# A change to a kernel

A Trainium2 kernel in raw Bass. Each change is traced through the code before it is run; then its result is given, and at the end why.

## The inputs

From the reference program:

~~~python
D_MODEL = 1024
BATCH = 1
SEQ = 256
DEPTH = 1
N_META = 16
EPS = 1e-6
BLOCK = 128
D_RNN = D_MODEL
RG_BLOCKS = 8
RG_BS = D_RNN // RG_BLOCKS
CONV_W = 4
RG_C = 8.0
MLA_HEADS = 16
Q_LORA = 384
KV_LORA = 256
QK_NOPE = 64
QK_ROPE = 32
V_DIM = 64
ROPE_BASE = 10000.0
PEER_HEADS = 8
PEER_NKEYS = 128
PEER_EXPERTS = PEER_NKEYS * PEER_NKEYS
PEER_QDIM = 256
PEER_TOPK = 16
IN_SIZES = (D_RNN, D_RNN, Q_LORA, KV_LORA, QK_ROPE, D_MODEL, D_MODEL)
IN_SPLITS = tuple(int(s) for s in np.cumsum(IN_SIZES)[:-1])
D_IN = int(sum(IN_SIZES))
DEPTH_2 = 2
N_A_LAYERS = DEPTH_2 // 2
N_B_LAYERS = DEPTH_2 - N_A_LAYERS
D_FF = ((8 * D_MODEL // 3) + 127) // 128 * 128
CONV_WIDTH = 31
HEAD_DIM = 128
N_HEADS = D_MODEL // HEAD_DIM
MOBA_BLOCK = 256
MOBA_TOPK = 3
Q_CHUNK = 32
RMS_EPS = 1e-6
LN_EPS = 1e-5
MACARON_WEIGHT = 0.5
NEG_INF = -1e30
_drawn_inputs = setup_inputs
def setup_inputs(seed=0):
    out = dict(first_inputs(seed))
    for name, value in second_inputs(seed + 1).items():
        if name != "x":
            out[name + "_2"] = value
    return out
def setup_inputs(seed=0):
    import zlib
    import numpy as np
    out = dict(_drawn_inputs(seed))
    spreads = {}
    factors = {'norm1_g': 3.36,
     'rg_ba': 8.0,
     'rg_bx': 6.246,
     'q_norm_g': 6.457,
     'kv_norm_g': 6.664,
     'final_g': 4.05,
     'ffn_norm_post_2': 3.606,
     'mix_norm_pre_2': 3.025,
     'mix_norm_post_2': 2.845,
     'conv_ln_b_2': 2.671,
     'kv_norm_2': 4.657,
     'norm2_g': 5.156,
     'conv_b_in_2': 4.89,
     'conv_b_dw_2': 3.556}
    for name, (base, spread) in spreads.items():
        noise = np.random.default_rng([zlib.crc32(name.encode()), seed]).standard_normal(out[name].shape)
        drawn = base * np.exp(spread * noise) if base else spread * noise
        out[name] = __import__('jax').numpy.asarray(drawn.astype(out[name].dtype))
    for name, factor in factors.items():
        out[name] = (out[name] * factor).astype(out[name].dtype)
    return out
~~~

## The kernel

This version passes the check below. Parts that the changes do not touch are left out, as marked.

~~~python
from contextlib import ExitStack
import numpy as np
import concourse.bass as bass
from concourse import mybir
F32 = mybir.dt.float32
F32R = mybir.dt.float32r
BF16 = mybir.dt.bfloat16
U32 = mybir.dt.uint32
ALU = mybir.AluOpType
ACT = mybir.ActivationFunctionType
AX = mybir.AxisListType.X
P = 128
D = 1024
DT = D // P
META = 16
SEQ = 256
T = META + SEQ
# ... lines 18 to 22 left out
PH, NK, TOPK = 8, 128, 16
FF = 2816
MT = FF // P
# ... lines 26 to 29 left out
RING = 3
AHEAD = 2
# ... lines 32 to 41 left out
STAGES = [("xr", 8), ("ckv", 2), ("kr", 1), ("cq", 3), ("gr", 8), ("grnn", 8), ("uq", 6), ("uk", 2),
# ... lines 43 to 45 left out
BASE = {}
_at = 0
for _name, _n in STAGES:
    BASE[_name] = _at
    _at += _n
NCHUNK = _at
COUNT = dict(STAGES)
LAG = 5
QO = []
# ... lines 55 to 57 left out
QO_AT = {_of: BASE["qo"] + _n for _n, _of in enumerate(QO)}
def build(nc, stream, vecs, rows_in, taps_in, rgw, h0_in, tokens_in, keys_in, rope_in, mask_in, dist_in, iota_in, ident_in,
          out):
    ctx = ExitStack()
    with ctx:
        def sb(name, shape, dt=F32):
            return ctx.enter_context(nc.sbuf_tensor(name, shape, dt))
        sems = {}
        def sem(name):
            if name not in sems:
                sems[name] = ctx.enter_context(nc.semaphore(name))
            return sems[name]
# ... lines 70 to 72 left out
        XH = sb("XH", [P, DT * T], F32R)
        XL = sb("XL", [P, DT * T], F32R)
# ... lines 75 to 88 left out
        out_ss, out_root, out_inv = tiny[:, 52:56], tiny[:, 56:58], tiny[:, 58:60]
        in_ss, in_root_, in_inv = tiny[:, 32:36], tiny[:, 36:38], tiny[:, 38:40]
        acc = [ctx.enter_context(nc.psum_tensor(f"acc{i}", [P, 512], F32)) for i in range(RING)]
        sums = ctx.enter_context(nc.psum_tensor("sums", [P, 512], F32))
        wide = ctx.enter_context(nc.psum_tensor("wide", [P, 4, 512], F32))
        def xt(x, n, nt=DT):
            return x[:, 0:nt * n].rearrange("p (t n) -> p t n", n=n)
        def ar(at, n, nt):
            return arena[:, at:at + nt * n].rearrange("p (t n) -> p t n", n=n)
        htok = res[:, :].rearrange("p (t n) -> p t n", n=D)
        rg = res[:, :].rearrange("p (g t n) -> p g t n", g=2, n=P)
        W = DT * T
# ... lines 101 to 125 left out
        XN = NK * SEQ - W
        assert o <= SQ
        sq = lambda n, nt=DT: ar(SQ, n, nt)
        xn = lambda n, nt=DT: ar(XN, n, nt)
# ... lines 130 to 164 left out
        parts_of = ar(XN, SEQ, 4)
        def doubled(n, g):
            at = 8448 + n * 2 * U if n < 4 else 11776
            return arena[:, at + g * U:at + (g + 1) * U]
        def conv_bank(q):
            return acc[(GO["cin"] + 16 + q) % RING]
# ... lines 171 to 177 stand in the diff
        rows_of = [zone[:, 0:D]] + [arena[:, at:at + D] for at in ROW_AT[1:]]
        bias = arena[:, 3072:3072 + D]
        bias_rest = arena[:, 26624:26624 + D]
        bias_parts = arena[:, 10752:11264].bitcast(BF16)
        pick = arena[:, 12352:12416].bitcast(BF16)
        iota = arena[:, pt_at:pt_at + NK]
# ... lines 184 to 190 left out
        def score_bank(h):
            return sums[:, :] if h == 0 else wide[:, h % 2, :]
# ... lines 193 to 214 left out
        def norm(name, src, nt, n, gain, goff, hi, lo):
            q = N()
            q.src, q.nt, q.n, q.gain, q.goff, q.hi, q.lo = src, nt, n, gain, goff, hi, lo
            q.tiles, q.index, q.splits = totals["tiles"], totals["norms"], totals["splits"]
# ... lines 219 to 224 left out
        def xsplit(name, nt, n, made=None, view=None):
            q = N()
            q.nt, q.n, q.splits = nt, n, totals["splits"]
            if made is None:
# ... lines 229 to 236 left out
        XHS, XLS = xt(XH, SEQ), xt(XL, SEQ)
# ... lines 238 to 247 left out
        ENDS = ["wout", "v", "ffn0", "cout", "ffn1", "ffn2", "qo", "ffn3"]
        WEIGHT = [1.0, 1.0, 0.5, 1.0, 0.5, 0.5, 1.0, 0.5]
        NEXT = ["n2", "pre0", "mixpre0", "pre1", "pre2", "kv2", "pre3", None]
        SPLIT = dict(n2=0, pre0=1, mixpre0=2, pre1=3, pre2=4, kv2=5, mixpre1=6, pre3=7)
        GAIN = dict(n2=("norm2", 0), pre0=("pre", 0), mixpre0=("mixpre", 0), pre1=("pre", 8), pre2=("pre", 16),
                    kv2=("kv2", 0), mixpre1=("mixpre", 8), pre3=("pre", 24))
        PIECES = [(0, 0), (0, 1), (1, 0), (1, 1)]
        NEW_ORDER = [(0, 0), (1, 0), (0, 1), (1, 1)]
        LN_ORDER = [("dw_joined", 2, 3), ("dw_joined", 4, 4), ("dw_joined", 6, 5), ("dw_joined", 8, 6),
                    ("dw_dve", 1, 0), ("dw_dve", 2, 1), ("dw_dve", 3, 2), ("dw_joined", 10, 7)]
        def piece(x, t, half):
            return x[:, t, half * 512:half * 512 + 512]
        def turned_into(k):
            return wide[:, (0, 2, 1, 3)[k // 2], (k % 2) * SEQ:(k % 2) * SEQ + SEQ]
        def gain_of(name):
            return lambda k: v_(GAIN[name][0], GAIN[name][1] + k)
        def rows_ready(B, r):
            if r < 3:
                return sem("rows"), 3 * B + r + 1
            return used, BASE[ENDS[B]] + COUNT[ENDS[B]]
        outputs_read = {"A": sem("read_by_act"), "V": sem("read_by_dve")}
        GO, EV, READ, OUTS, tally = {}, {}, {}, [], {"A": 0, "V": 0}
# ... lines 270 to 286 left out
        used, hi_done, lo_done = sem("chunk_used"), sem("w_hi"), sem("w_lo")
# ... lines 288 to 291 left out
        def _(sp):
            half = DT * T // 2
            for n in range(2):
                sp.dma_start(arena[:, n * half:(n + 1) * half], h0_in[:, n * half:(n + 1) * half]).then_inc(sem(f"tokens{n}"), 16)
# ... lines 296 to 298 left out
            for dst, src in [(ident[:, :], ident_in), (iota16[:, :], iota_in[:, 0:TOPK]), (iota, iota_in),
# ... lines 300 to 302 left out
                sp.dma_start(dst, src).then_inc(sem("consts"), 16)
# ... lines 304 to 314 left out
            for n, (t, half) in enumerate(NEW_ORDER):
                sp.wait_ge(sem("h_new"), 4 * 7 + n + 1)
                sp.dma_start(out[:, t * D + half * 512:t * D + half * 512 + 512],
                             piece(htok, t, half)).then_inc(sem("stored"), 16)
# ... lines 319 to 321 left out
        def _(act):
            def split(c, at=None):
                if at is None:
                    if c >= NCHUNK:
                        return
                    at, turns = c, c // RING + 1
                else:
                    turns = (at - c % RING) // RING + 1 if isinstance(at, int) else at
                act.wait_ge(landed[c % RING], 16 * turns)
                if c >= RING:
                    act.wait_ge(used, at - RING + 1)
                act.activation(whi[:, c % RING, :], raw[:, c % RING, :], ACT.Copy).then_inc(hi_done, 1)
            def split_loop(c, i, step):
                act.wait_ge(landed[c % RING], 16 * (c // RING + 1) + 16 * (step // RING) * i)
                act.wait_ge(used, c - RING + 1 + step * i)
                act.activation(whi[:, c % RING, :], raw[:, c % RING, :], ACT.Copy).then_inc(hi_done, 1)
            def do_norm(name, split_later=False, each=None):
                q = norms[name]
                for k in range(q.nt):
# ... lines 341 to 344 left out
                    act.activation(sq(q.n)[:, k, :], q.src[:, k, :], ACT.Square).then_inc(sem("squares"), 1)
# ... lines 346 to 348 left out
            def norm_root(name):
                q = norms[name]
                act.wait_ge(sem("sumsq"), q.index + 1)
                act.activation(rstd[:, 0:q.n], sums[:, 0:q.n], ACT.Sqrt, bias=epst[:, 0:1],
                               scale=1.0 / (P * q.nt)).then_inc(sem("rms"), 1)
            def preload(fn):
                at = 61 + [ACT.Sqrt, ACT.Silu, ACT.Sigmoid].index(fn)
                act.activation(tiny[:, at:at + 1], tiny[:, 60:61], fn)
            def bound(B):
                w2 = WEIGHT[B] ** -2
                for r, (t, half) in enumerate(PIECES):
                    if B < 2:
                        act.wait_ge(sem("summed"), 4 * B + r + 1)
                        src = piece(htok, t, half)
                    else:
                        act.wait_ge(*rows_ready(B, r))
                        src = wide[:, r, :]
                    act.activation(squares_of[:, r, :], src, ACT.Square,
                                   accum_out=out_ss[:, r:r + 1]).then_inc(sem("out_sq"), 1)
                    if half:
                        act.wait_ge(sem("out_sq"), 4 * B + r + 1)
# ... lines 370 to 376 left out
                gain = gain_of(name)
                for k in range(DT):
                    if k % 2 == 0:
                        act.wait_ge(sem("turned"), 4 * B + k // 2 + 1)
                    act.activation(XHS[:, k, :], turned_into(k), ACT.Copy, scale=gain(k)).then_inc(sem("in_hi"), 1)
                    if B > 0 and k % 4 == 3:
                        half = k // 4
# ... lines 384 to 387 left out
                if name == "kv2":
                    for p in range(4):
                        act.wait_ge(sem("in_lo"), DT * SPLIT["kv2"] + 2 * p + 2)
                        act.activation(HF[:, 2 * p:2 * p + 2, :].rearrange("p t n -> p (t n)"),
                                       wide[:, (0, 2, 1, 3)[p], :], ACT.Copy).then_inc(sem("kept"), 1)
            def in_root(B, then):
                act.wait_ge(sem("in_total"), B)
                act.activation(in_root_, in_ss[:, 0:2], ACT.Sqrt, bias=epst, scale=1.0 / D).then_inc(sem("in_rms"), 1)
                if then is not None:
                    preload(then)
# ... lines 398 to 411 left out
            def only_split(stage):
                for k in range(COUNT[stage]):
                    split(BASE[stage] + k + AHEAD)
# ... lines 415 to 489 left out
            def turned_probs(h):
# ... lines 491 to 494 left out
                act.activation(PT[0:META, h % 2, 512 + P:768], wide[0:META, 3, P:SEQ], ACT.Copy).then_inc(sem("a1pt"), 1)
            exps(0)
            act.wait_ge(used, BASE["uv"] + 2)
            act.activation(V1[:, 0, :], wide[:, 0:2, :], ACT.Copy).then_inc(sem("v1"), 1)
            for q in range(2):
                act.activation(V1[0:META, 2, q * 512:(q + 1) * 512], acc[uv_bank(q)][0:META, :], ACT.Copy).then_inc(sem("v1"), 1)
# ... lines 501 to 514 left out
            def attention2():
# ... lines 516 to 525 left out
                def turned_probs(h):
# ... lines 527 to 529 left out
                    act.activation(pt[:, h % 2, 0:512], acc[2][:, :], ACT.Copy).then_inc(sem("a2pt"), 1)
                def out_hi(h):
                    act.wait_ge(sem("a2pv"), h + 1)
                    if h >= 3:
                        act.wait_ge(used, QO_AT["o", h - 3] + 1)
# ... lines 535 to 571 left out
            def gelu(c, j, at, cnt):
                act.wait_ge(used, cnt)
# ... lines 574 to 600 left out
            def body(i, last=False):
                for u in range(6):
                    if last:
                        split(b + NK - 6 + u + AHEAD)
                    else:
                        split_loop(b + MIX + u + AHEAD, i, 6)
# ... lines 607 to 614 left out
            def coef_hi(j, at, cnt):
                if cnt is not None:
                    act.wait_ge(used, cnt)
# ... lines 618 to 624 left out
            preload(ACT.Sqrt)
            n = (NK - 3) // 6
            with act.Fori(0, n) as i:
                for u in range(1, 7):
                    split_loop(b + u + AHEAD, i, 6)
# ... lines 630 to 635 left out
            def ffn(f):
                b, mb = BASE[f"ffn{f}"], MT * f
                def silu(m, cnt):
                    act.wait_ge(sem("gate_scaled"), cnt)
                    act.activation(sgate[:, m % 2, :], sgate[:, m % 2, :], ACT.Silu).then_inc(sem("silu"), 1)
                def h_hi(m, cnt, at_used):
                    act.wait_ge(sem("h_full"), cnt)
# ... lines 643 to 656 stand in the diff
                    split_loop(c + 3, i, 6) if i is not None else split(c + 3)
                    if k == MT - 2:
                        preload(ACT.Sqrt)
                    h_hi(m, mb + m + 1 + jm, c + j)
                    split_loop(c + 4, i, 6) if i is not None else split(c + 4)
                step(0, None)
# ... lines 663 to 666 left out
                for k in range(2 * n + 1, MT - 1):
                    step(k, None)
                split(b + 3 * MT - 1 + 2)
# ... lines 670 to 672 left out
            in_root(2, ACT.Sigmoid)
            def double(k):
                n = DW_PE.index(k)
# ... lines 676 to 702 left out
            preload(ACT.Sqrt)
            act.wait_ge(sem("ln_var"), 1)
            act.activation(ln[:, 6:8], ln[:, 4:6], ACT.Sqrt, bias=tiny[:, 1:2]).then_inc(sem("ln_rms"), 1)
            preload(ACT.Silu)
            q = norms["conv"]
            for k in range(DT + 1):
                if k < DT:
                    act.wait_ge(sem("ln_x"), k + 1)
                    act.activation(xn(SEQ)[:, k, :], UC[:, k, :], ACT.Silu, bias=v_("ln_b", k),
# ... lines 712 to 715 left out
            preload(ACT.Sqrt)
            only_split("cout")
# ... lines 718 to 720 left out
            in_root(5, None)
# ... lines 722 to 724 left out
            def for_queries(k):
                act.wait_ge(sem("kept"), 4)
                act.wait_ge(used, BASE["v2"] + k + 1)
                act.activation(XHS[:, k, :], HF[:, k, :], ACT.Copy, scale=v_("mixpre", 8 + k)).then_inc(sem("in_hi"), 1)
# ... lines 729 to 734 left out
            for t in range(2):
                act.activation(V2[:, t, :], wide[:, 2 * t:2 * t + 2, :], ACT.Copy, scale=in_inv[:, t:t + 1]).then_inc(sem("v2"), 1)
# ... lines 737 to 740 left out
        def _(dve):
# ... lines 742 to 748 left out
            def split(c):
                if c >= NCHUNK:
                    return
                dve.wait_ge(hi_done, c + 1)
                V.tensor_tensor(wlo[:, c % RING, :], raw[:, c % RING, :], whi[:, c % RING, :].bitcast(F32),
                                ALU.subtract).then_inc(lo_done, 1)
            def split_loop(c, i, step):
                dve.wait_ge(hi_done, c + 1 + step * i)
                V.tensor_tensor(wlo[:, c % RING, :], raw[:, c % RING, :], whi[:, c % RING, :].bitcast(F32),
                                ALU.subtract).then_inc(lo_done, 1)
            def x_lo(name, one=None):
                q = norms[name]
                for k in range(q.nt) if one is None else (one,):
# ... lines 762 to 765 left out
                norm_x(name)
                x_lo(name)
            def norm_x(name):
                q = norms[name]
                dve.wait_ge(sem("rms"), q.index + 1)
                link(V.reciprocal(rstd[:, 0:q.n], rstd[:, 0:q.n]))
# ... lines 772 to 779 stand in the diff
                        .then_inc(sem("in_lo"), 1)
            def bound(B):
                w2 = WEIGHT[B] ** -2
                def add_rows(r):
                    t, half = PIECES[r]
                    dve.wait_ge(*rows_ready(B, r))
                    V.scalar_tensor_tensor(out=piece(htok, t, half), in0=wide[:, r, :], scalar=0.5 if B == 0 else 1.0,
                                           in1=piece(htok, t, half), op0=ALU.mult, op1=ALU.add).then_inc(sem("summed"), 1)
                def half_of(t):
                    dve.wait_ge(sem("out_sq"), 4 * B + 2 * t + 1)
                    V.tensor_scalar(out_ss[:, 2 * t:2 * t + 1], out_ss[:, 2 * t:2 * t + 1], w2 / D, w2 * EPS, ALU.mult,
                                    ALU.add).then_inc(sem("out_half"), 1)
# ... lines 792 to 834 stand in the diff
            def in_inverse(B):
                dve.wait_ge(sem("in_rms"), B)
                V.reciprocal(in_inv, in_root_).then_inc(sem("in_recip"), 1)
            def in_rstd(B):
                dve.wait_ge(sem("in_rb"), B)
                link(V.tensor_copy(rstd[:, 0:SEQ], sums[:, SEQ:2 * SEQ]))
            def only_split(stage):
                for k in range(COUNT[stage]):
                    split(BASE[stage] + k + AHEAD)
# ... lines 844 to 859 left out
            def conv4(k):
                dve.wait_ge(READ["xr"], EV["xr"] + k + 1)
                link(V.tensor_scalar(XC[:, k, :], XR[:, k, :], v_("conv_w", 24 + k), v_("conv_b", k), ALU.mult, ALU.add))
                for s in range(1, 4):
                    ins = V.scalar_tensor_tensor(out=XC[:, k, s:T], in0=XR[:, k, 0:T - s], scalar=v_("conv_w", 8 * (3 - s) + k),
                                                 in1=XC[:, k, s:T], op0=ALU.mult, op1=ALU.add)
# ... lines 866 to 881 left out
            V.tensor_tensor(KRT[64:96, :], KRT[64:96, :], KTMP[64:96, :], ALU.add).then_inc(sem("krt"), 1)
            only_split("cq")
# ... lines 884 to 922 left out
            def scan(k):
                V.tensor_tensor_scan(HR[:, k, :], XR[:, k, :], II[:, k, :], 0.0, ALU.mult, ALU.add).then_inc(sem("lru_done"), 1)
# ... lines 925 to 927 left out
            for n in range(16):
# ... lines 929 to 936 left out
                if n % 4 == 1:
                    dve.wait_ge(*OUTS[GO["uq"] + n])
                    for i in range(4):
                        V.tensor_tensor(Q1[64:96, n // 4 * 4 + i, :], qt[32 * i:32 * i + 32, 0, :], qt[32 * i:32 * i + 32, 1, :],
                                        ALU.add).then_inc(sem("q1"), 1)
# ... lines 942 to 950 left out
                    V.tensor_copy(K1[0:64, 2 * j + 1, :], m[64:128, 0:T]).then_inc(outputs_read["V"], 1)
            def scores(h):
                dve.wait_ge(sem("a1sc"), h + 1)
                for t in range(2):
# ... lines 955 to 958 left out
                    V.tensor_tensor(PR[:, s, 0:w], score_bank(h)[:, at:at + w], mask1[:, t, 0:w], ALU.add).then_inc(sem("a1sr"), 1)
# ... lines 960 to 977 left out
            V.tensor_copy(V1[:, 1, :].rearrange("p (a n) -> p a n", a=2), wide[:, 2:4, :]).then_inc(sem("v1_middle"), 1)
            b = BASE["gatt"]
            for p in range(18):
# ... lines 981 to 988 left out
                if p >= 9 and p <= 16:
# ... lines 990 to 992 left out
                    V.scalar_tensor_tensor(out=SG[:, k, :], in0=SG[:, k, :], scalar=1.0, in1=bank("wro", k)[:, 0:SEQ],
                                           op0=ALU.add, op1=ALU.mult).then_inc(READ["wro"], 1)
# ... lines 995 to 998 left out
            def attention2():
                pr = ar(12288, SEQ, 4)
                def masked(h):
# ... lines 1002 to 1004 left out
                    for t in range(2):
                        m = 2 * h + t
                        s, w = m % 4, KEYS["a2"][t]
                        V.scalar_tensor_tensor(out=pr[:, s, 0:w], in0=DIST[:, t, 0:w], scalar=float(2.0 ** (-(h + 1))),
                                               in1=acc[1][:, t * P:t * P + w], op0=ALU.mult, op1=ALU.add).then_inc(sem("a2sr"), 1)
# ... lines 1010 to 1024 left out
                for h in range(H2):
                    if h >= 1:
                        masked(h - 1)
                    split(QO_AT["q", h] + AHEAD)
                    dve.wait_ge(used, QO_AT["q", h] + 1)
                    V.scalar_tensor_tensor(out=Q2[:, h, :], in0=acc[0][:, 0:SEQ], scalar=SCALE2, in1=rstd[:, 0:SEQ],
# ... lines 1031 to 1033 left out
                    if h >= LAG:
                        split(QO_AT["o", h - LAG] + AHEAD)
                    if h >= 3:
                        out_lo(h - 3)
                masked(7)
                split(QO_AT["o", 3] + AHEAD)
                probs(7)
                out_lo(5)
                split(QO_AT["o", 4] + AHEAD)
                out_lo(6)
                split(QO_AT["o", 5] + AHEAD)
                out_lo(7)
                split(QO_AT["o", 6] + AHEAD)
                split(QO_AT["o", 7] + AHEAD)
            x_lo("o1")
            b = BASE["wao"]
            dve.wait_ge(READ["gatt"], EV["gatt"] + DT)
            for k in range(DT):
                split(b + k + AHEAD)
                dve.wait_ge(used, b + k + 1)
                V.scalar_tensor_tensor(out=SA[:, k, :], in0=SA[:, k, :], scalar=1.0, in1=bank("wao", k)[:, 0:SEQ],
                                       op0=ALU.add, op1=ALU.mult).then_inc(READ["wao"], 1)
                dve.wait_ge(READ["wao"], EV["wao"] + k + 1)
                V.tensor_tensor(xn(SEQ)[:, k, :], SA[:, k, :], SG[:, k, :], ALU.add).then_inc(sem("x_full"), 1)
            x_lo("mixed")
            only_split("wout")
            bound(0)
            only_split("wq")
# ... lines 1062 to 1069 left out
            for t in range(2):
                for h in range(PH):
# ... lines 1072 to 1077 left out
                    link(V.tensor_tensor(cand.rearrange("p (a b) -> p a b", b=16),
                                         TV[:, m, :].unsqueeze(2).to_broadcast([P, 16, 16]),
                                         TV[:, m + 1, :].unsqueeze(1).to_broadcast([P, 16, 16]), ALU.add))
# ... lines 1081 to 1098 left out
            for t in range(2):
                for f, (sel, dst) in enumerate([(CAF, E1), (CBF, E2)]):
                    for h in (0, 4):
# ... lines 1102 to 1106 left out
                        link(V.tensor_reduce(dst[:, at:at + 64].rearrange("p (h k) -> p h k", h=4), eqb, AX, ALU.add))
# ... lines 1108 to 1154 left out
            def gate_group(m, g, chunks):
# ... lines 1156 to 1158 left out
                V.tensor_tensor(dst, dst, wide[:, m % 2, :].rearrange("p (a j) -> p j a", a=4),
# ... lines 1160 to 1167 left out
            def body(i, last=False):
                for u in range(6):
                    for m in GROUPS[u]:
                        if not (last and m == 7):
                            one_hots(m + 1, 8 * i + m + 1)
                        if m == GROUPS[u][0]:
# ... lines 1174 to 1176 left out
                            else:
                                split_loop(BASE["u"] + MIX + u + AHEAD, i, 6)
# ... lines 1179 to 1184 left out
            def coef_lo(j, at, cnt):
                dve.wait_ge(sem("coef_hi"), cnt)
# ... lines 1187 to 1195 left out
            with dve.Fori(0, n) as i:
                for u in range(1, 7):
                    split_loop(b + u + AHEAD, i, 6)
# ... lines 1199 to 1201 left out
                if j + 2 < NK:
                    coef_lo(j + 2, j + 2, j + 3)
            bound(1)
            def ffn(f):
                b, mb = BASE[f"ffn{f}"], MT * f
                def gate_scaled(m, g3, at_used):
# ... lines 1208 to 1235 stand in the diff
                    sp_(c + 4)
                step(0, None)
                n = 10 if f < 3 else 9
                with dve.Fori(0, n) as i:
                    step(1, i)
                    step(2, i)
                for k in range(2 * n + 1, MT - 1):
                    step(k, None)
                split(b + 3 * MT - 1 + 2)
                bound((2, 4, 5, 7)[f])
            ffn(0)
            link(V.memset(UP[:, :, 0:TAPS - 1], 0.0))
            b = BASE["cin"]
            chained = {}
            def tap(k, s):
                if s == 0:
                    dve.wait_ge(READ["cin"], EV["cin"] + k + 1)
                    ins = V.tensor_scalar(UC[:, k, :], UP[:, k, 0:SEQ], v_("w_dw", k), v_("b_dw", k), ALU.mult, ALU.add)
                else:
                    dve.wait_ge(chain, chained[k])
                    ins = V.scalar_tensor_tensor(out=UC[:, k, :], in0=UP[:, k, s:s + SEQ], scalar=v_("w_dw", 8 * s + k),
                                                 in1=UC[:, k, :], op0=ALU.mult, op1=ALU.add)
# ... lines 1258 to 1263 left out
            def join(q):
# ... lines 1265 to 1267 left out
                V.scalar_tensor_tensor(out=UC[64 * g:64 * g + 64, DW_PE[n], :], in0=conv_bank(q)[0:64, 0:SEQ],
                                       scalar=vec[0:64, VEC["b_dw2"] + q:VEC["b_dw2"] + q + 1], in1=parts_of[0:64, q % 4, :],
                                       op0=ALU.add, op1=ALU.add).then_inc(sem("dw_joined"), 1)
            for k in range(16):
# ... lines 1272 to 1274 left out
                if k % 2:
# ... lines 1276 to 1283 left out
                    V.scalar_tensor_tensor(out=UP[:, j, TAPS - 1:], in0=hfull[:, j % 2, :],
                                           scalar=v_("b_in", j), in1=sgate[:, j % 2, :], op0=ALU.add,
# ... lines 1286 to 1304 left out
            dve.wait_ge(sem("ln_spread"), 1)
            for k in range(DT):
                link(V.tensor_tensor(UC[:, k, :], UC[:, k, :], sums[:, SEQ:2 * SEQ], ALU.mult))
                V.tensor_tensor(UC[:, k, :], UC[:, k, :], acc[2][:, 0:SEQ], ALU.subtract).then_inc(sem("ln_x"), 1)
                if k >= 3:
                    x_lo("conv", k - 3)
            for k in range(DT - 3, DT):
                x_lo("conv", k)
            only_split("cout")
            bound(3)
            ffn(1)
            ffn(2)
            for k in range(8):
                split(BASE["k2"] + k + AHEAD)
                if k == 0:
                    in_inverse(5)
                if k == 1:
# ... lines 1322 to 1326 left out
            def for_queries(k):
                dve.wait_ge(sem("in_hi"), DT * SPLIT["mixpre1"] + k + 1)
                V.scalar_tensor_tensor(out=XLS[:, k, :], in0=HF[:, k, :], scalar=v_("mixpre", 8 + k),
                                       in1=XHS[:, k, :].bitcast(F32), op0=ALU.mult, op1=ALU.subtract).then_inc(sem("in_lo"), 1)
# ... lines 1331 to 1339 left out
        def _(pe):
# ... lines 1341 to 1356 left out
            def chunk_out(dst, c, xh, xl, name=None, halfway=None):
                for k in range(DT):
                    if name is not None:
                        pe.wait_ge(sem("x_lo"), norms[name].splits + k + 1)
                    ins = passes(dst, c % RING, k, xh[:, k, :], xl[:, k, :], k == 0, k == DT - 1)
                    if halfway is not None and k == DT // 2 - 1:
                        halfway()
                return ins
            def first_pair(c, dst0, dst1, hi, hi0, lo, lo0, xh=XHS, xl=XLS, B=None):
                def high(ks):
                    for k in ks:
# ... lines 1368 to 1391 left out
            def in_spread(B):
                pe.wait_ge(sem("in_recip"), B)
                for h in range(2):
                    ins = mm(sums[:, SEQ + h * P:SEQ + (h + 1) * P], in_inv[:, h:h + 1].to_broadcast([P, P]),
                             ident[:, :], start=True, stop=True)
                ins.then_inc(sem("in_rb"), 1)
# ... lines 1398 to 1403 left out
            def turn_half(B, half):
                src = hn if B == 0 else htok
                for p in (2 * half, 2 * half + 1):
                    pe.wait_ge(sem("h_new"), 4 * B + 2 * (p // 2) + 2)
# ... lines 1408 to 1412 left out
            def lin(stage, name, n=SEQ, after_pair=None):
                b, first = BASE[stage], 0
                if name in SPLIT or name in PAIRED and stage in ("xr", "wao"):
# ... lines 1416 to 1419 left out
                    else:
                        made = sem("in_hi"), DT * SPLIT[name], sem("in_lo"), DT * SPLIT[name]
# ... lines 1422 to 1428 left out
                for k in range(first, COUNT[stage]):
                    pe.wait_ge(lo_done, b + k + 1)
                    free(stage, k)
                    chunk_out(bank(stage, k)[:, 0:n], b + k, q.hi[:, :, q.n - n:q.n], q.lo[:, :, q.n - n:q.n],
                              name if k == 0 else None,
                              (lambda: in_spread(after_pair)) if k == 2 and after_pair in (2, 5) else None).then_inc(used, 1)
# ... lines 1435 to 1457 left out
                                ins.then_inc(sem("rows"), 1)
# ... lines 1459 to 1547 left out
            for p in range(18):
                if p < 16:
# ... lines 1550 to 1554 left out
                    chunk_out(bank("gatt", p)[:, 0:SEQ], b + p, hi, lo, "yin" if p == 8 else None).then_inc(used, 1)
# ... lines 1556 to 1561 left out
            def attention2():
# ... lines 1563 to 1565 left out
                def q_chunk(h):
                    c = QO_AT["q", h]
                    pe.wait_ge(lo_done, c + 1)
                    if h == 0:
                        pe.wait_ge(READ["k2"], EV["k2"] + 8)
                        for k in range(DT):
                            pe.wait_ge(sem("in_lo"), DT * SPLIT["mixpre1"] + k + 1)
                            ins = passes(acc[0][:, 0:SEQ], c % RING, k, XHS[:, k, :], XLS[:, k, :], k == 0, k == DT - 1)
                        ins.then_inc(used, 1)
                    else:
                        pe.wait_ge(sem("q2_read"), h)
                        chunk_out(acc[0][:, 0:SEQ], c, XHS, XLS).then_inc(used, 1)
# ... lines 1578 to 1648 left out
            def u_chunk(j, at_lo, at_read, halfway=None):
                pe.wait_ge(lo_done, at_lo)
                pe.wait_ge(READ["u"], at_read)
                chunk_out(bank("u", j)[:, 0:SEQ], b + j, XHS, XLS, halfway=halfway).then_inc(used, 1)
# ... lines 1653 to 1658 left out
            for n, src in enumerate((E1, E2, TKG)):
                for t in range(2):
                    at = (n % 2) * 256 + t * P
                    ins = nc.tensor.transpose(wide[:, n // 2, at:at + P], src[:, t * P:(t + 1) * P], ident[:, :])
# ... lines 1663 to 1667 left out
            def gate_products(m, g):
# ... lines 1669 to 1672 left out
                for a in range(4):
                    second, first = of_group(onehots, s, 0)[:, a, 1, :], of_group(onehots, s, 1)[:, a, :, :]
                    for n, part in enumerate((first[:, 0, :], first[:, 1, :], last_part(s)[:, a, :])):
                        ins = mm(wide[:, s, a * P:(a + 1) * P], part, second, start=n == 0, stop=n == 2)
                ins.then_inc(sem("g_mm"), 1)
            with pe.Fori(0, BODIES) as i:
                for u in range(6):
                    m = GROUPS[u][0]
                    halfway = u in (1, 2, 4, 5)
                    u_chunk(MIX + u, b + MIX + u + 1 + 6 * i, e + MIX + u - 2 + 6 * i,
                            (lambda: gate_products(m, 8 * i + m)) if halfway else None)
                    for m in GROUPS[u][1 if halfway else 0:]:
                        gate_products(m, 8 * i + m)
            def rows_out(c, xh, xl, first, last=False):
                for t, half in PIECES:
                    dst, x = wide[:, 2 * t + half, :], slice(t * P, t * P + P)
                    w = slice(half * 512, half * 512 + 512)
# ... lines 1690 to 1692 left out
                    if last and (t, half) != (1, 1):
                        ins.then_inc(sem("rows"), 1)
# ... lines 1695 to 1702 left out
            n = (NK - 3) // 6
            with pe.Fori(0, n) as i:
                for u in range(1, 7):
                    v_chunk(u, b + u + 1 + 6 * i, u + 1 + 6 * i)
            for j in range(6 * n + 1, NK):
                v_chunk(j, b + j + 1, j + 1, last=j == NK - 1)
# ... lines 1709 to 1719 stand in the diff
                    chunk_out(acc[c % RING][:, 0:SEQ], c, XHS, XLS).then_inc(used, 1)
                def down(c, k, at, cnt, first=False, last=False):
                    pe.wait_ge(lo_done, at + 1)
                    pe.wait_ge(sem("h_lo"), cnt)
                    rows_out(c, hh[:, k % 2, :], hl[:, k % 2, :], first, last).then_inc(used, 1)
                first_pair(b, acc[b % RING][:, 0:SEQ], acc[(b + 1) % RING][:, 0:SEQ], sem("in_hi"),
                           DT * SPLIT[f"pre{f}"], sem("in_lo"), DT * SPLIT[f"pre{f}"],
# ... lines 1727 to 1734 stand in the diff
                with pe.Fori(0, 10) as i:
                    step(1, i)
                    step(2, i)
                down(b + 3 * MT - 1, MT - 1, b + 3 * MT - 1, mb + MT, last=True)
                bound((2, 4, 5, 7)[f])
            ffn(0)
# ... lines 1741 to 1769 left out
            for t, half in PIECES:
                mm(wide[:, 2 * t + half, :], pick[0:96, :], bias_parts[0:96, half * 512:half * 512 + 512], start=True, stop=False,
                   skip_group_check=True)
            pe.wait_ge(sem("ln_scales"), 1)
            for at, dst in ((8, sums[:, SEQ:2 * SEQ]), (10, acc[2][:, 0:SEQ])):
# ... lines 1775 to 1778 left out
            tokens_out("cout", "conv", BANKS, None, biased=True)
# ... lines 1780 to 1789 left out
        def _(pool):
# ... lines 1791 to 1807 left out
            pool.dma_start(rows_of[0], rows_in[0]).then_inc(sem("row0"), 16)
            pool.wait_ge(used, BASE["v"] + NK)
            pool.dma_start(rows_of[1], rows_in[1]).then_inc(sem("row1"), 16)
# ... lines 1811 to 1835 left out
            for n in range(2, 5):
                pool.wait_ge(used, BASE["ffn0"] + 40 + 4 * n)
                pool.dma_start(rows_of[n], rows_in[n]).then_inc(sem(f"row{n}"), 16)
            pool.dma_start(arena[:, 11264:11776], dist_in).then_inc(sem("dist"), 16)
            for n, B in ((5, 2), (6, 3)):
                pool.wait_ge(sem("h_new"), 4 * B + 4)
                pool.dma_start(rows_of[n], rows_in[n]).then_inc(sem(f"row{n}"), 16)
# ... lines 1843 to 1851 left out
def _layout(x, meta_tokens, norm1_g, w_in, conv_w, conv_b, rg_wa, rg_ba, rg_wx, rg_bx, rg_lambda,
# ... lines 1853 to 1899 left out
    rows = np.stack([np.broadcast_to(g, (P, D)) for g in gains])
# ... lines 1901 to 1911 left out
    half = ROPE // 2
    inv = np.power(f(10000.0), -np.arange(half, dtype=f) * f(2.0 / ROPE)).astype(f)
# ... lines 1914 to 1939 left out
~~~

## The check

Each version is built for the chip and then run in the instruction-level simulator with its race detector on. The run must end, and the outputs must be finite and agree with the reference within bounds. A version can fail by a data race, a semaphore race, a deadlock, NaN or inf, wrong values, a read of memory that it has not written, or a refusal by the build. The simulator fills memory that was never written with NaN and refuses most reads of bytes that still belong to an earlier tile.

## Change 1, to the kernel above

~~~diff
--- before.py
+++ after.py
@@ -171,7 +171,7 @@
         ln = tiny[:, 16:32]
         KTMP = arena[:, XN:XN + T]
         HF = ar(16384, SEQ, DT)
-        z = ar(XN, 512, 2)
+        z = ar(XN, 512, 4)
         hn = arena[:, XN:XN + 2 * D].rearrange("p (t n) -> p t n", n=D)
         squares_of = ar(SQ, 512, 4)
         ROW_AT = [None, 0, 1024, 14336, 15360, 0, 1024]
@@ -643,14 +643,17 @@
                     if at_used is not None:
                         act.wait_ge(used, at_used)
                     act.activation(hh[:, m % 2, :], hfull[:, m % 2, :], ACT.Copy).then_inc(sem("h_hi"), 1)
-                in_root((1, 3, 4, 6)[f], ACT.Silu)
+                in_root((1, 3, 4, 6)[f], None)
                 split(b + 3)
+                preload(ACT.Silu)
                 silu(0, mb + 1)
+                split(b + 4)
                 h_hi(0, mb + 1, None)
                 def step(k, i):
                     c = b + 2 + 3 * k
                     m = k + 1
-                    split_loop(c + 2, i, 6) if i is not None else split(c + 2)
+                    if k > 0:
+                        split_loop(c + 2, i, 6) if i is not None else split(c + 2)
                     j = 0 if i is None else 6 * i
                     jm = 0 if i is None else 2 * i
                     silu(m, mb + m + 1 + jm)
@@ -772,8 +775,8 @@
                 for k in range(q.nt):
                     V.scalar_tensor_tensor(out=xn(q.n)[:, k, :], in0=q.src[:, k, :], scalar=v_(q.gain, q.goff + k),
                                            in1=rstd[:, 0:q.n], op0=ALU.mult, op1=ALU.mult).then_inc(sem("x_full"), 1)
-            def lo_of_turned(I, gain, src):
-                for k in range(DT):
+            def lo_of_turned(I, gain, src, ks):
+                for k in ks:
                     dve.wait_ge(sem("in_hi"), DT * I + k // 2 * 2 + 2)
                     V.scalar_tensor_tensor(out=XLS[:, k, :], in0=src(k), scalar=gain(k),
                                            in1=XHS[:, k, :].bitcast(F32), op0=ALU.mult, op1=ALU.subtract)\
@@ -792,43 +795,58 @@
                 def invert(t):
                     dve.wait_ge(sem("out_rms"), 2 * B + t + 1)
                     link(V.reciprocal(out_inv[:, t:t + 1], out_root[:, t:t + 1]))
-                def scaled(t, half, n):
-                    inv, row = out_inv[:, t:t + 1], rows_of[B - 1][:, half * 512:half * 512 + 512]
+                def with_row(r):
+                    t, half = PIECES[r]
+                    dve.wait_ge(*rows_ready(B, r))
+                    V.tensor_tensor(z[:, r, :], wide[:, r, :], rows_of[B - 1][:, half * 512:half * 512 + 512],
+                                    ALU.mult).then_inc(sem("with_row"), 1)
+                def new_rows(t, half):
+                    inv, r = out_inv[:, t:t + 1], 2 * t + half
                     if B == 0:
-                        V.tensor_scalar(piece(hn, t, half), piece(htok, t, half), inv, None, ALU.mult).then_inc(sem("h_new"), 1)
+                        ins = V.tensor_scalar(piece(hn, t, half), piece(htok, t, half), inv, None, ALU.mult)
                     elif B == 1:
-                        V.scalar_tensor_tensor(out=piece(htok, t, half), in0=piece(htok, t, half), scalar=inv, in1=row,
-                                               op0=ALU.mult, op1=ALU.mult).then_inc(sem("h_new"), 1)
+                        ins = V.scalar_tensor_tensor(out=piece(htok, t, half), in0=piece(htok, t, half), scalar=inv,
+                                                     in1=rows_of[0][:, half * 512:half * 512 + 512], op0=ALU.mult, op1=ALU.mult)
                     else:
-                        V.scalar_tensor_tensor(out=z[:, n % 2, :], in0=wide[:, 2 * t + half, :], scalar=inv, in1=row,
-                                               op0=ALU.mult, op1=ALU.mult).then_inc(sem("scaled"), 1)
-                def added(t, half, n):
-                    if B >= 2:
-                        dve.wait_ge(sem("scaled"), 4 * (B - 2) + n + 1)
-                        V.tensor_tensor(piece(htok, t, half), piece(htok, t, half), z[:, n % 2, :], ALU.add).then_inc(sem("h_new"), 1)
+                        dve.wait_ge(sem("with_row"), 4 * (B - 2) + r + 1)
+                        ins = V.scalar_tensor_tensor(out=piece(htok, t, half), in0=z[:, r, :], scalar=inv,
+                                                     in1=piece(htok, t, half), op0=ALU.mult, op1=ALU.add)
+                    ins.then_inc(sem("h_new"), 1)
                 if B == 0:
                     dve.wait_ge(sem("tokens_in"), 16)
                 if B == 1:
                     dve.wait_ge(sem("unparked"), 16)
+                if B > 0:
+                    dve.wait_ge(sem(f"row{B - 1}"), 16)
                 if B < 2:
                     for r in range(4):
                         add_rows(r)
                         if r == 2:
                             half_of(0)
+                    invert(0)
+                    new_rows(0, 0)
+                    half_of(1)
+                    invert(1)
+                    for t, half in NEW_ORDER[1:]:
+                        new_rows(t, half)
                 else:
                     half_of(0)
-                if B > 0:
-                    dve.wait_ge(sem(f"row{B - 1}"), 16)
-                invert(0)
-                scaled(0, 0, 0)
-                half_of(1)
-                added(0, 0, 0)
-                invert(1)
-                for n in range(1, 4):
-                    scaled(*NEW_ORDER[n], n)
-                    added(*NEW_ORDER[n], n)
+                    with_row(0)
+                    invert(0)
+                    new_rows(0, 0)
+                    with_row(2)
+                    half_of(1)
+                    with_row(1)
+                    invert(1)
+                    new_rows(1, 0)
+                    new_rows(0, 1)
+                    with_row(3)
+                    new_rows(1, 1)
                 if NEXT[B] is not None:
-                    lo_of_turned(SPLIT[NEXT[B]], gain_of(NEXT[B]), turned_into)
+                    lo_of_turned(SPLIT[NEXT[B]], gain_of(NEXT[B]), turned_into, range(4))
+                    if B in (1, 3, 4, 6):
+                        split(BASE[ENDS[B]] + COUNT[ENDS[B]] + AHEAD)
+                    lo_of_turned(SPLIT[NEXT[B]], gain_of(NEXT[B]), turned_into, range(4, DT))
                     if B > 0:
                         dve.wait_ge(sem("in_sq"), 4 * B)
                         V.tensor_tensor(in_ss[:, 0:2], in_ss[:, 0:2], in_ss[:, 2:4], ALU.add).then_inc(sem("in_total"), 1)
@@ -1208,28 +1226,30 @@
                     dve.wait_ge(used, at_used)
                     V.tensor_tensor(sgate[:, m % 2, :], acc[g3][:, 0:SEQ], rstd[:, 0:SEQ],
                                     ALU.mult).then_inc(sem("gate_scaled"), 1)
-                def h_full(m, u3, at_used, cnt):
+                def h_full(m, u3, at_used, cnt, then_split=None):
                     dve.wait_ge(sem("silu"), cnt)
                     V.tensor_tensor(sgate[:, m % 2, :], sgate[:, m % 2, :], rstd[:, 0:SEQ], ALU.mult).then_inc(sem("silu_scaled"), 1)
                     dve.wait_ge(used, at_used)
                     dve.wait_ge(sem("silu_scaled"), cnt)
                     V.tensor_tensor(hfull[:, m % 2, :], sgate[:, m % 2, :], acc[u3][:, 0:SEQ], ALU.mult).then_inc(sem("h_full"), 1)
+                    if then_split is not None:
+                        split(then_split)
                     dve.wait_ge(sem("h_hi"), cnt)
                     V.tensor_tensor(hl[:, m % 2, :], hfull[:, m % 2, :], hh[:, m % 2, :].bitcast(F32),
                                     ALU.subtract).then_inc(sem("h_lo"), 1)
-                split(b + 2)
                 in_inverse((1, 3, 4, 6)[f])
-                split(b + 3)
                 in_rstd((1, 3, 4, 6)[f])
                 gate_scaled(0, b % RING, b + 1)
-                h_full(0, (b + 1) % RING, b + 2, mb + 1)
+                split(b + 3)
+                h_full(0, (b + 1) % RING, b + 2, mb + 1, b + 4)
                 def step(k, i):
                     c = b + 2 + 3 * k
                     m = k + 1
                     sp_ = (lambda x: split_loop(x, i, 6)) if i is not None else split
                     j = 0 if i is None else 6 * i
                     jm = 0 if i is None else 2 * i
-                    sp_(c + 2)
+                    if k > 0:
+                        sp_(c + 2)
                     gate_scaled(m, c % RING, c + 1 + j)
                     sp_(c + 3)
                     h_full(m, (c + 1) % RING, c + 2 + j, mb + m + 1 + jm)
@@ -1709,11 +1729,11 @@
             bound(1)
             def ffn(f):
                 b, mb = BASE[f"ffn{f}"], MT * f
-                def gate(c, at, cnt, halfway=None):
+                def gate(c, at, cnt):
                     pe.wait_ge(lo_done, at + 1)
                     if cnt is not None:
                         pe.wait_ge(sem("gate_scaled"), cnt)
-                    chunk_out(acc[c % RING][:, 0:SEQ], c, XHS, XLS, halfway=halfway).then_inc(used, 1)
+                    chunk_out(acc[c % RING][:, 0:SEQ], c, XHS, XLS).then_inc(used, 1)
                 def up(c, at, was, cnt):
                     pe.wait_ge(lo_done, at + 1)
                     pe.wait_ge(was, cnt)
@@ -1727,8 +1747,9 @@
                            B=(1, 3, 4, 6)[f])
                 def step(k, i):
                     c, j, jm = b + 2 + 3 * k, 0 if i is None else 6 * i, 0 if i is None else 2 * i
-                    gate(c, c + j, mb + k + 1 + jm if k else None,
-                         (lambda: in_spread((1, 3, 4, 6)[f])) if k == 0 else None)
+                    if k == 0:
+                        in_spread((1, 3, 4, 6)[f])
+                    gate(c, c + j, mb + k + 1 + jm if k else None)
                     up(c + 1, c + 1 + j, sem("h_full") if k else sem("gate_scaled"), mb + k + 1 + jm)
                     down(c + 2, k, c + 2 + j, mb + k + 1 + jm, first=k == 0)
                 step(0, None)
~~~

### Trace

1. Hunks in order.
 - `z` grows from 2 to 4 pieces of 512 in the arena at XN.
 - ACT ffn prelude: `in_root(..., None)`, then `split(b + 3)`, `preload(ACT.Silu)`, `silu(0)`, a new `split(b + 4)`, `h_hi(0)`. `step(0)` drops its c+2 split.
 - DVE `lo_of_turned` takes `ks`.
 - DVE `bound`: `scaled`/`added` become `with_row`/`new_rows`, semaphore "scaled" becomes "with_row", the row wait moves earlier, and a split is put between the two halves of `lo_of_turned`.
 - DVE ffn prelude: splits b+2, b+3 and b+4 move.
 - PE: `in_spread` moves from mid-chunk to before `gate` at k = 0.

2. Space of `z`. XN = 128*256 - 8*272 = 30592. Four pieces end at 32640, inside the 32768 columns that XN is counted back from. Who else uses 31616..32640 during bounds 2 to 7? `xn(SEQ)` and `hn` cover exactly 30592..32640. The conv `xn` is consumed by `x_lo("conv", k)` on DVE, and bound(3) writes `z` only after the cout rows are ready. `hn` belongs to bound 0. `squares_of` starts at SQ, whose value is on a left-out line, as are the places of `hh`, `hl` and `sgate`. Nothing printed collides.

3. Split order on DVE. Old order: b+2, b+3, then b+4 in step 0. New order: b+2 inside `bound` (`BASE[ENDS[B]] + COUNT[ENDS[B]] + AHEAD`, B in 1, 3, 4, 6), b+3 after `gate_scaled(0)`, b+4 inside `h_full(0)`, then step 0 gives b+5 and b+6, and step 1 starts at c+2 = b+7. No chunk is missed or doubled, if each ffn stage follows its ENDS stage, which the partly left-out STAGES does not fully show. On ACT: b+3, b+4, then step 0 gives c+3 = b+5 and c+4 = b+6. The two sequences agree.

4. Can the prelude deadlock? DVE's split(b+2) waits `hi_done` b+3. ACT's split(b+2) is not printed, but it must precede `in_root`, since split(b+3) follows it there. It waits `used` >= b, which the finished stage already supplies, so it does not need the later `in_lo` increments by any printed line.
 - ACT `in_root` waits in_total, given by DVE in `bound`. DVE `in_inverse` waits in_rms. PE finishes `first_pair`, then `in_spread` waits in_recip and raises in_rb. DVE `in_rstd` continues and `gate_scaled(0)` waits `used` b+1, already met.
 - DVE split(b+3) needs ACT split(b+3), which needs `used` b+1. ACT `silu(0)` waits gate_scaled mb+1. ACT split(b+4) needs `used` b+2, given by the first pair.
 - DVE `h_full(0)` raises h_full, then split(b+4) waits hi_done b+5, which ACT gives before `h_hi(0)`. DVE then waits h_hi, which ACT gives after h_full. No cycle closes.
 - PE `gate(b+2)` needs lo_done b+3, given in `bound`. `up` needs b+4, `down` needs b+5 and h_lo mb+1. All arrive.

5. Middle and last trips: the Fori steps 1 and 2 keep every c+2 split, because only k = 0 skips it. `Fori(0, 10)` and its tail are untouched. Activation tables: the Sqrt comes before `preload(ACT.Silu)`, with only a Copy in between, and the ScalarE page says copy sits in every set.

6. `in_spread` now runs between chunks. It writes `sums[:, 256:512]` with start=True, a bank separate from `acc`. DVE reads it only after in_rb. It closes there.

7. The "with_row" counts. Issue order is r = 0, 2, 1, 3. new_rows(0,0) waits base+1, met by r = 0. new_rows(1,0) has r = 2 and waits base+3, after r = 0, 2, 1. new_rows(0,1) waits only base+2, which r = 0 and r = 2 could meet without r = 1; yet the preceding instruction on the same queue already waited for base+3. new_rows(1,1) waits base+4. For B = 7 the base is 20, with 20 earlier increments. The read-after-write on `z` is guarded each time.

8. Operands. `with_row` takes one PSUM input and one SBUF input; `new_rows` takes two SBUF tensors and a [P,1] scalar, all starting at partition 0. That is legal.

9. Row buffers. rows_of[5] lands on rows_of[1] (column 0) after h_new >= 12; by then all four with_row of bound 2 were waited for by new_rows(1,1). rows_of[6] over rows_of[2] is held the same way by 16. The earlier wait on `row0` in bound 1 depends on pool lines left out; the printed row0 DMA precedes the pool's wait on the v stage.

10. PSUM banks in `bound` for B >= 2. ACT runs, for r = 0..3, `act.wait_ge(*rows_ready(B, r))` and then Square on `wide[:, r, :]`, raising out_sq. DVE now reads the same banks in `with_row(r)` behind `dve.wait_ge(*rows_ready(B, r))` only. Both waits are met by the same PE increment, so any exclusion must come from neighbouring waits. The Trainium skill's PSUM page says a ScalarE read together with a VectorE read of one bank and quadrant is a collision.
 - with_row(0): behind `half_of(0)`, which waits out_sq >= 4B+1. Square 0 has completed. Held.
 - with_row(1): behind `half_of(1)`, out_sq >= 4B+3. Squares 0..2 are done. Held.
 - with_row(3): behind `invert(1)`, out_rms 2B+2, after both squares of t = 1. Held.
 - with_row(2): issued after `invert(0)` and `new_rows(0, 0)` but before `half_of(1)`. What has DVE seen? out_sq >= 4B+1, out_rms >= 2B+1, rows >= 3B+3. The first out_rms covers t = 0, that is squares 0 and 1. None of these says that Square 2 has finished.

11. Numbers for B = 2: ACT's Square on bank 2 waits rows >= 9 and raises out_sq to 11. DVE's with_row(2) waits rows >= 9 and nothing at 11; the wait for out_sq >= 11 is in `half_of(1)`, the next instruction. In the other direction, Square 2 waits on nothing raised after with_row(2). The two reads of `wide[:, 2, :]`, all 128 partitions, are unordered. After the first root, ACT goes on to Square 2 while DVE does a reciprocal and one 512-wide op and then reads bank 2, so overlap is within reach.

12. Did the old text have this order? `scaled(1, 0, 1)` came after `half_of(1)` and `invert(1)`, so bank 2 was read by DVE only after its Square. Elsewhere ACT's "kv2" copy waits for `in_lo` per bank pair before re-reading `wide`, and `lo_of_turned` waits for both ACT reads of a bank (`k // 2 * 2 + 2`). Those waits keep reader from reader, and with_row(2) lacks such a wait.

13. PE's reuse: turns into banks 0 and 2 wait h_new >= 4B+2, after with_row(0), with_row(2) and invert(1); banks 1 and 3 wait 4B+4, after with_row(3). Held.

14. Weighing: split order, counts, space and row buffers close. The one open place is with_row(2) against ACT's Square of piece 2, first met in bound(2). The forecast is a PSUM bank conflict there; the remaining doubt is whether two unordered reads are reported when their timing happens to miss.

Verdict before the run: it fails with a data race (chance of passing: 31 in 100).

### Result

The version failed with a data race.

~~~text
PsumBankConflict: PSUM bank conflict (core 0): DVE READ(wide) and the earlier Activation READ(wide) both use PSUM bank 6, partitions 0-31, and nothing orders them: the earlier instruction is Activation instruction #1238 and engine DVE is only synchronized with Activation instructions through #1237.
Prior Instruction I-1803 : ACT Activation wait:S[rows]>=9 out=[dt.float32@arena_set+29440:[[32768, 128], [1, 512]], dt.float32@tiny_set+54:[[64, 128], [1, 1]]] in=[dt.float32@wide_set+1024:[[2048, 128], [1, 512]], 0, 1, 0] func=ActivationFunctionType.Square  update:S[out_sq]++1
Current Instruction I-5012 : DVE TensorTensor wait:S[rows]>=9 out=[dt.float32@arena_set+31616:[[32768, 128], [1, 512]]] in=[dt.float32@wide_set+1024:[[2048, 128], [1, 512]], dt.float32@arena_set:[[32768, 128], [1, 512]]] op=AluOpType.mult  update:S[with_row]++1
~~~

## Trying a fix

Steps 10 and 11 found this: I-5012 is `with_row(2)` and I-1803 the Square of piece 2, both reading `wide` at bank 6 behind `rows` >= 9. The wait for `out_sq` >= 11 sits in `half_of(1)`, so that call must precede `with_row(2)`; the other three are held already.

~~~diff
--- before.py
+++ after.py
@@ -835,6 +835,6 @@
                     invert(0)
                     new_rows(0, 0)
+                    half_of(1)
                     with_row(2)
-                    half_of(1)
                     with_row(1)
                     invert(1)
~~~

With `half_of(1)` first, DVE has seen `out_sq` >= 4B+3 before it reads piece 2, in every bound from 2 to 7. Square 2 waits for nothing that `with_row(2)` or `half_of(1)` raises by a printed line, so no cycle should appear. Counts and space are unchanged; the message places the Square's output at 29440, clear of `z`. The doubt left is a hidden fault in the moved splits or the wider `z`, whose neighbours are partly left out. Chance of passing: 86 in 100.

The patched version passed the check.

The run confirms that the check no longer finds the two reads of piece 2 unordered; the patched version was not run on a chip. It cures the fault with one moved call, and gives up only that `with_row(2)` could start before Square 2 ended. "the other three are held already" rests, for `with_row(3)`, on the left-out line that raises `out_rms`. A `dve.wait_ge(sem("out_sq"), 4 * B + r + 1)` in `with_row` would cover all four.

## Why change 1 failed

The PSUM page gives the deciding rule: two engines may not use one bank and quadrant unordered, reads included. Before the change, `scaled(1, 0, 1)` came after `half_of(1)`, which protected piece 2. A chip would be harmed whenever the reads overlap: the page measured ScalarE-read against VectorE-read raising `PSUM_COLLISION` and returning wrong data. How often they would overlap here was not measured.

The trace in hindsight. The forecast of the trace was right, and by the right cause: steps 10 and 11 hold on recount. One side remark in step 12 is false: "waits for `in_lo` per bank pair". Each p copies one bank, `wide[:, (0, 2, 1, 3)[p], :]`, after the two `in_lo` increments of its two halves. Step 10 on `with_row(3)` and the part of step 13 about that bank rest on the left-out line that raises `out_rms`; step 2 on the unseen places of `hh`, `hl` and `sgate`; step 3 on partly left-out STAGES; step 4 on an unprinted ACT split(b+2). The first result settles step 14's doubt, since the checker reports the unordered reads, and the patched version passed with the moved splits and the wider `z` in place.

To carry over. When a PSUM read moves earlier on one engine, check that a wait still covers the other engine's read of that bank; a shared wait on the producer does not order two readers.
